# A change to a kernel

A Trainium2 kernel in raw Bass. Each change is traced through the code before it is run; then its result is given, and at the end why.

## The inputs

From the reference program:

~~~python
D_MODEL = 1024
BATCH = 1
SEQ = 256
DEPTH = 1
D_CONV = D_MODEL
CONV_WIDTH = 3
N_HEADS = 16
HEAD_DIM = 64
D_ATTN = N_HEADS * HEAD_DIM
ATTN_PATTERNS = ((128, 1), (512, 4), (2048, 16))
QB = 128
IN_COLS = 4 * D_CONV + 4 * D_ATTN + 2 * D_MODEL
EPS = 1e-6
DEPTH_2 = 2
N_MEM = 256
MAIN_W = 3 * D_MODEL // 4
N_HEADS_2 = MAIN_W // HEAD_DIM
MEM_HEADS = 4
MEM_W = D_MODEL - MAIN_W
MEM_HEAD_DIM = MEM_W // MEM_HEADS
MIX_W = MAIN_W + MEM_W
NSA_KV_HEADS = 1
NSA_KV_W = NSA_KV_HEADS * HEAD_DIM
CMP_LEN = 32
CMP_STRIDE = 16
CMP_HIDDEN = 4 * HEAD_DIM
SLC_BLOCK = 64
SLC_TOPK = 16
WINDOW = 512
NSA_Q_CHUNK = 64
FORCE_SCORE = 1.0e4
MOBA_BLOCK = 256
MOBA_TOPK = 3
MOBA_Q_CHUNK = 8
REL_BUCKETS = 32
REL_MAX_DIST = 128
D_FF = 2816
CONV_W = 3
N_A = DEPTH_2 // 2
N_B = DEPTH_2 - N_A
ALPHA = (2.0 * DEPTH_2) ** 0.25
BETA = (8.0 * DEPTH_2) ** -0.25
LN_EPS = 1e-5
NEG_INF = -1e30
TINY = 1e-30
A_IN = sum(A_IN_SIZES)
B_IN_SIZES = (MAIN_W, MEM_W)
B_IN = sum(B_IN_SIZES)
def setup_inputs(seed=0):
    out = dict(first_inputs(seed))
    for name, value in second_inputs(seed + 1).items():
        if name != "x":
            out[name + "_2"] = value
    return out
def setup_inputs(seed=0):
    import zlib
    import numpy as np
    out = dict(_drawn_inputs(seed))
    spreads = {}
    factors = {'norm_g': 3.77,
     'b_merge': 8.0,
     'final_g': 2.834,
     'a_cmp_pe_k_2': 8.0,
     'a_cmp_w1_k_2': 3.04,
     'a_cmp_w2_k_2': 3.168,
     'a_cmp_pe_v_2': 5.93,
     'a_w_mem_kv_2': 2.859,
     'b_w_mem_kv_2': 2.878,
     'ffn_conv_b_2': 8.0}
    for name, (base, spread) in spreads.items():
        noise = np.random.default_rng([zlib.crc32(name.encode()), seed]).standard_normal(out[name].shape)
        drawn = base * np.exp(spread * noise) if base else spread * noise
        out[name] = jnp.asarray(drawn.astype(out[name].dtype))
    for name, factor in factors.items():
        out[name] = (out[name] * factor).astype(out[name].dtype)
    return out
~~~

## The kernel

This version passes the check below. Parts that the changes do not touch are left out, as marked.

~~~python
from contextlib import ExitStack
import numpy as np
import concourse.bass as bass
from concourse import mybir
F32 = mybir.dt.float32
F32R = mybir.dt.float32r
BF16 = mybir.dt.bfloat16
ALU = mybir.AluOpType
ACT = mybir.ActivationFunctionType
AX = mybir.AxisListType
P = 128
T = 256
NT = T // P
D = 1024
KT = D // P
DH = 64
PAIRS1 = 8
PAIRS2 = 6
NCMP = 15
CMP_STRIDE, CMP_LEN = 16, 32
CMP = 16
FT = 2816 // P
EPS_RMS, EPS_LN = 1e-6, 1e-5
ALPHA = 4.0 ** 0.25
# ... lines 25 to 27 left out
BIASW = 384
RELW = 512
CAUSAL = P + T
RING = 3
PER1 = 9
B_FIRST = KT
B_MIX = B_FIRST + PAIRS1 * PER1
B_KM0 = B_MIX + 3 * KT
B_NSA = B_KM0 + 2
# ... lines 37 to 39 left out
B_KM = B_ROWS0 + KT
B_FFN0 = B_KM + 2
B_VM = B_FFN0 + 3 * FT
B_MOBA = B_VM + 2
B_QK = B_MOBA + PAIRS2
B_ROWS1 = B_QK + 2 * PAIRS2 + 2
B_FFN1 = B_ROWS1 + KT
N_BLOCKS = B_FFN1 + 3 * FT
# ... lines 48 to 53 stand in the diff
def cmp_block(n):
    return B_CMP + n + n // 2
def pair_at(n):
    return B_CMP + 3 * n + 2 if n < CMP_BLOCKS // 2 else B_CMP + CMP_BLOCKS + n
def slot_of(b):
    return b % RING
class Chain:
    def __init__(self, engine, sem, per=0):
        self.engine, self.sem, self.per, self.n, self.i = engine, sem, per, 0, 0
# ... lines 63 to 70 left out
def build_program(nc, a):
    ctx = ExitStack()
    with ctx:
# ... lines 74 to 77 left out
        bank = [ctx.enter_context(nc.psum_tensor(f"bank{n}", [P, 512], F32)) for n in range(4)]
# ... lines 79 to 82 left out
        wh = [sb(f"wh{n}", [P, KT, P], F32R) for n in range(RING)]
        wl = [sb(f"wl{n}", [P, KT, P], F32R) for n in range(RING)]
        x_tok = sb("x_tok", [P, NT, D])
        z = sb("z", [P, NT, D])
        xh = sb("xh", [P, KT, T], F32R)
        xl = sb("xl", [P, KT, T], F32R)
        gb = sb("gb", [P, 2, D])
        gbt = sb("gbt", [P, 10, KT])
# ... lines 91 to 95 left out
        memh = sb("memh", [P, KT, T], F32R)
        meml = sb("meml", [P, KT, T], F32R)
# ... lines 98 to 100 left out
        bias = sb("bias", [P, 2, BIASW])
# ... lines 102 to 142 left out
        xf = pt[:, :, :, :].rearrange("p b a (s t) -> p (b a s) t", s=2)
# ... lines 144 to 151 left out
        split_h, split_l, used = sem("split_h"), sem("split_l"), sem("used")
# ... lines 153 to 156 left out
        dchf = [sem("dve_ffn0"), sem("dve_ffn1")]
        rel_ps, rel_sb, rel_out = sem("rel_ps"), sem("rel_sb"), sem("rel_out")
        mem_in, mem_h, mem_l = sem("mem_in"), sem("mem_h"), sem("mem_l")
        out_done, seen = sem("out_done"), sem("scores_seen")
# ... lines 161 to 167 stand in the diff
            for nm in norms:
                S[nm, what] = one
        x_in, gb_in = [sem(f"x_in{t}") for t in range(NT)], sem("gb_in")
        def turned_x(nm, k):
            bk = bank[(0 if nm in ("n0", "n3") else 4) + k // 2]
            return bk[:, (k % 2) * T:(k % 2 + 1) * T]
        def norm_wait(engine, nm, what, count):
            before = norms.index(nm) - first_norm.get(what, 0)
            engine.wait_ge(S[nm, what], before * per_norm[what] + count)
        for ph in ("p1", "p3", "p5", "pm3", "pm5"):
            for what in ("s", "max", "exp", "prob", "turned", "pt_act", "pt_dve", "o", "oh", "ol"):
# ... lines 179 to 189 left out
        for what in ("blk", "blkh", "blkl", "hid_out", "hid_in", "hid", "w2", "cmp", "q", "gate", "gate_in",
                     "fill", "parts", "rg", "prob_pool"):
# ... lines 192 to 196 left out
        def _(sp):
# ... lines 198 to 202 left out
            sp.dma_start(gbt[:, :, :], a["gains_t"]).then_inc(gains_in, 16)
            for b in range(RING):
                load(b, slot_of(b))
# ... lines 206 to 216 left out
            for b in range(N_BLOCKS // RING * RING, N_BLOCKS):
                sp.wait_ge(split_l, b - RING + 1)
                load(b, slot_of(b))
            for t in range(NT):
                norm_wait(sp, "n5", "z", t + 1)
# ... lines 222 to 224 left out
        def _(pool):
# ... lines 226 to 228 left out
            pool.affine_select(out=ident[:, :], in_=ident[:, :], compare_op=ALU.not_equal, fill=1.0,
# ... lines 230 to 232 left out
            def rstd(nm, t, eps):
                norm_wait(pool, nm, "var", t + 1)
# ... lines 235 to 238 left out
            def load_gb(gain, shift):
                pool.dma_start(gb[:, 0, :], gain.partition_broadcast(P)).then_inc(gb_in, 16)
                if shift is not None:
                    pool.dma_start(gb[:, 1, :], shift.partition_broadcast(P)).then_inc(gb_in, 16)
            def tail(nm, shift):
                pool.wait_ge(gb_in, 16 + 32 * (norms.index(nm) - 1))
                for t in range(NT):
                    norm_wait(pool, nm, "z", t + 1)
                    last = pool.tensor_tensor(x_tok[:, t, :], z[:, t, :], gb[:, 0, :], ALU.mult)
                    if shift:
                        chain.link(last)
                        last = pool.tensor_tensor(x_tok[:, t, :], x_tok[:, t, :], gb[:, 1, :], ALU.add)
# ... lines 251 to 256 stand in the diff
            def alibi(i):
                if not isinstance(i, int) or i:
                    pool.wait_ge(S["p1", "max"], i * 4)
                pool.dma_start(bias[:, :, 0:T], a["alibi"][bass.ds(i, 1)].rearrange(
# ... lines 261 to 279 left out
            def relative(ph, i, per):
                if i > 0:
                    pool.wait_ge(S[ph, "max"], i * per)
                pool.dma_start(bias[:, :, :], skewed_rows(i)).then_inc(S[ph, "bias_in"], 16)
# ... lines 284 to 288 left out
            pool.tensor_tensor(meml[:, :, :], memf[:, :, :], memh[:, :, :].bitcast(F32), ALU.subtract
                               ).then_inc(mem_l, 1)
            for t in range(NT):
                rstd("n1", t, EPS_RMS)
            low_odd("n1")
            tail("n1", False)
            norm_wait(pool, "n1", "x", 2)
# ... lines 296 to 311 left out
            for nm, g, b, row in (("n2", "ln2_g_2", "ln2_b_2", 0),
                                  ("n3", "ln1_g_2", "ln1_b_2", 1),
                                  ("n4", "ln2_g_2", "ln2_b_2", 1)):
# ... lines 315 to 318 left out
                norm_wait(pool, nm, "x", 2)
                load_gb(a[g][row], a[b][row])
                if nm == "n3":
# ... lines 322 to 327 left out
        def _(act):
            chain = Chain(act, ach)
            def make_high(slot, loads):
                act.wait_ge(landed[slot], loads * 16)
                act.activation(wh[slot][:, :, :], raw[slot][:, :, :], ACT.Copy).then_inc(split_h, 1)
            def refill(i, b, per=RING):
                if isinstance(i, int) and b + per * i + RING >= N_BLOCKS:
                    return
                act.wait_ge(used, i * per + (b + 1))
                make_high(slot_of(b), i * (per // RING) + ((b + RING) // RING + 1))
            def norm_var(nm, centred):
                for t in range(NT):
                    norm_wait(act, nm, "mean" if centred else "sum", t + 1)
                    if t:
                        norm_wait(act, nm, "var", t)
                    act.activation(sq[:, :], (z if nm != "n0" else x_tok)[:, t, :], ACT.Square,
# ... lines 344 to 366 stand in the diff
                    cols = s384(t) if causal else slice(t * T, (t + 1) * T)
                    src = sc[:, branch, h, cols] if causal else bank[h][:, cols]
                    act.activation(to[:, branch, h, cols], src, ACT.Exp, bias=mx[:, c:c + 1], scale=-1.0,
                                   accum_out=den[:, c:c + 1]).then_inc(S[ph, "exp"], 1)
# ... lines 371 to 380 left out
            act.activation(bmh[:, :, :], bm[:, :, :], ACT.Copy, scale=0.5).then_inc(ach, 1)
# ... lines 382 to 385 left out
            act.wait_ge(used, B_FIRST)
            act.activation(v_all[:, 1, :], ysum[1][:, :], ACT.Copy).then_inc(v_up[0], 1)
            refill(0, KT - 1)
            def first(i):
                def made(p):
                    act.wait_ge(used, i * PER1 + (B_FIRST + p + 1))
# ... lines 392 to 394 left out
                act.activation(q_s[:, :], bank[0][:, 0:T], ACT.Copy, scale=-0.125
# ... lines 396 to 398 left out
                act.activation(k_s[:, :], bank[1][:, 0:T], ACT.Copy).then_inc(S["p1", "free_act"], 1)
                again(1)
                made(2)
                act.activation(t_a[:, :], bank[2][:, 0:T], ACT.Copy).then_inc(S["p1", "free_act"], 1)
# ... lines 403 to 410 left out
                act.wait_ge(S["p1", "turned"], i * 2 + 1)
                act.activation(pt[:, 0, 0, 0:CAUSAL], bank[5][:, 0:CAUSAL], ACT.Copy
                               ).then_inc(S["p1", "pt_act"], 1)
                made(5)
                act.activation(t_c[:, :], bank[2][:, 0:T], ACT.Tanh, scale=0.5).then_inc(S["p1", "tz"], 1)
                again(5)
                made(6)
                act.activation(t_d[:, :], bank[0][:, 0:T], ACT.Tanh, scale=0.5).then_inc(S["p1", "ta"], 1)
# ... lines 419 to 423 left out
                act.activation(gates[:, 0, bass.ds(i, 1), :], bank[1][:, 0:T].unsqueeze(1), ACT.Tanh,
                               scale=0.5, bias=bmh[:, 0, bass.ds(i, 1)]).then_inc(S["p1", "free_act"], 1)
# ... lines 426 to 430 left out
                act.activation(gates[:, 1, bass.ds(i, 1), :], bank[2][:, 0:T].unsqueeze(1), ACT.Tanh,
                               scale=0.5, bias=bmh[:, 1, bass.ds(i, 1)]).then_inc(S["p1", "free_act"], 1)
# ... lines 433 to 436 left out
            def merge(i, buf=0):
                act.wait_ge(S["p2", "m"], i + 1)
                act.activation(mh[:, buf, :], t_c[:, :], ACT.Copy, scale=0.5).then_inc(S["p2", "mh"], 1)
# ... lines 440 to 443 left out
            for n in range(2):
                part = slice(n * KT // 2, (n + 1) * KT // 2)
                act.activation(memh[:, part, :], memf[:, part, :], ACT.Copy).then_inc(mem_h, 1)
# ... lines 447 to 457 left out
            def memory_keys(b):
                act.wait_ge(used, b + 2)
                for n in range(2):
                    act.activation(km[:, n, :], bank[2 + n][:, 0:T], ACT.Copy).then_inc(kv_free, 1)
# ... lines 462 to 467 left out
            def pt_evac(ph, want, dst, src):
                act.wait_ge(S[ph, "turned"], want)
                act.activation(dst, src, ACT.Copy).then_inc(S[ph, "pt_act"], 1)
# ... lines 471 to 495 left out
            act.wait_ge(used, b + 1)
            refill(0, b)
            act.wait_ge(used, b + 2)
            act.activation(ks2[0:DH, CMP:], bank[1][0:DH, 0:T], ACT.Copy).then_inc(S["p3", "free_act"], 1)
            act.activation(ks2[DH:P, CMP:], bank[1][0:DH, 0:T], ACT.Copy).then_inc(S["p3", "free_act"], 1)
            act.activation(kw2[0:DH, :], bank[1][DH:P, 0:T], ACT.Copy).then_inc(S["p3", "free_act"], 1)
            act.activation(kw2[DH:P, :], bank[1][DH:P, 0:T], ACT.Copy).then_inc(S["p3", "free_act"], 1)
            act.wait_ge(S["p3", "blk"], 1)
            act.activation(blkh[:, :, :, :], blk[:, :, :, :], ACT.Copy).then_inc(S["p3", "blkh"], 1)
# ... lines 505 to 507 left out
            act.activation(t_c[:, 72:144], t_c[:, 0:72], ACT.Tanh, scale=0.5).then_inc(S["p3", "free_act"], 1)
            refill(0, b + 3)
            def queries(i):
                n = QUERY_BLOCK[i]
                act.wait_ge(used, pair_at(n) + 1)
# ... lines 513 to 527 left out
            act.activation(ks2[0:DH, 0:CMP], bank[3][0:DH, 128:144], ACT.Copy).then_inc(S["p3", "cmp"], 1)
            act.activation(ks2[DH:P, 0:CMP], bank[3][0:DH, 128:144], ACT.Copy).then_inc(S["p3", "cmp"], 1)
            act.activation(vc[:, :], bank[3][0:16, 192:256], ACT.Copy).then_inc(S["p3", "cmp"], 1)
# ... lines 531 to 534 left out
            def compressed_exps(i):
                act.wait_ge(S["p3", "max"], i * 12 + 12)
                for h in range(2):
                    for t in range(NT):
                        c = 8 + 2 * h + t
                        act.activation(prc[i % 2][:, h, t, 0:NCMP], scc[:, h, t, 0:NCMP], ACT.Exp,
                                       bias=mx[:, c:c + 1], scale=-1.0, accum_out=den[:, c:c + 1]
# ... lines 542 to 546 left out
            norm_wait(act, "n1", "x", 2)
# ... lines 548 to 573 left out
            def ffn(ph, layer, b0):
                def base(i):
                    act.activation(t_a[:, :], bank[0][:, 0:T], ACT.Identity,
                                   bias=convf[:, layer, bass.ds(i, 1), 3], scale=convf[:, layer, bass.ds(i, 1), 2]
# ... lines 578 to 581 left out
                def high(i, buf=0):
                    act.wait_ge(S[ph, "m"], i + 1)
                    act.activation(mh[:, buf, :], t_c[:, :], ACT.Copy).then_inc(S[ph, "mh"], 1)
                act.wait_ge(used, b0 + 1)
# ... lines 586 to 590 left out
                def body(i):
                    bb = b0 + 2
                    act.wait_ge(used, i * RING + (bb + 1))
# ... lines 594 to 599 left out
                    else:
                        refill(i, bb + 1)
                        act.wait_ge(used, i * RING + (bb + 3))
# ... lines 603 to 612 left out
            act.wait_ge(used, B_VM + 2)
# ... lines 614 to 617 left out
            act.wait_ge(used, B_QK)
            norm_wait(act, "n3", "x", 2)
            act.activation(v_all[:, 1, 0:512], bank[6][:, :], ACT.Copy).then_inc(v_up[1], 1)
            refill(0, B_QK - 1)
            def moba(i):
                b = B_QK + 2 * i
                act.wait_ge(used, b + 1)
                act.activation(q_s[:, :], bank[0][:, 0:T], ACT.Copy, scale=-0.125
                               ).then_inc(S["p5", "free_act"], 1)
                refill(0, b)
                act.wait_ge(used, b + 2)
                act.activation(k_s[:, :], bank[1][:, 0:T], ACT.Copy).then_inc(S["p5", "free_act"], 1)
# ... lines 630 to 640 left out
            for n in range(2):
                act.wait_ge(used, b + 1 + n)
                act.activation(qall[:, PAIRS2 + n, :], bank[n][:, 0:T], ACT.Copy, scale=-0.125
# ... lines 644 to 651 left out
            norm_var("n4", True)
            norm_high("n4", 6, 7)
            refill(0, B_FFN1 - 1)
            ffn("f1", 1, B_FFN1)
            norm_var("n5", True)
        @block.vector
        def _(dve):
            chain = Chain(dve, dch)
            def make_low(slot, count):
                dve.wait_ge(split_h, count)
                dve.tensor_tensor(wl[slot][:, :, :], raw[slot][:, :, :], wh[slot][:, :, :].bitcast(F32),
                                  ALU.subtract).then_inc(split_l, 1)
            def refill(i, b, per=RING):
                if isinstance(i, int) and b + per * i + RING >= N_BLOCKS:
                    return
                make_low(slot_of(b), i * per + (b + RING + 1))
            def low(dst, src, high, s):
# ... lines 669 to 675 stand in the diff
                                          ).then_inc(S[nm, "xf"], 1)
                    else:
# ... lines 678 to 693 stand in the diff
                for t in range(NT):
                    if t == 0:
                        norm_wait(dve, nm, "half", 1)
                    else:
                        dve.wait_ge(used, last_block + 1)
                    ins = dve.scalar_tensor_tensor(out=z[:, t, :], in0=x_tok[:, t, :], scalar=alpha,
                                                   in1=ysum[t][:, :], op0=ALU.mult, op1=ALU.add,
                                                   accum_out=st[:, t:t + 1])
                    if centred:
                        chain.link(ins)
                        dve.tensor_scalar(st[:, 4 + t:5 + t], st[:, t:t + 1], -1.0 / D, None,
# ... lines 705 to 710 stand in the diff
                        norm_wait(dve, nm, "mean", t + 1)
                        dve.scalar_tensor_tensor(out=x_tok[:, t, :], in0=z[:, t, :], scalar=st[:, 4 + t:5 + t],
                                                 in1=gb[:, 0, :], op0=ALU.add, op1=ALU.mult
                                                 ).then_inc(S[nm, "off"], 1)
                    for t in range(NT):
                        norm_wait(dve, nm, "off", t + 1)
                        norm_wait(dve, nm, "rstd", t + 1)
                        dve.scalar_tensor_tensor(out=x_tok[:, t, :], in0=x_tok[:, t, :],
                                                 scalar=st[:, 10 + t:11 + t], in1=gb[:, 1, :],
                                                 op0=ALU.mult, op1=ALU.add).then_inc(S[nm, "z"], 1)
                    return
                for t in range(NT):
                    norm_wait(dve, nm, "rstd", t + 1)
                    if centred:
                        norm_wait(dve, nm, "mean", t + 1)
                        dve.tensor_scalar(z[:, t, :], z[:, t, :], st[:, 4 + t:5 + t],
                                          st[:, 10 + t:11 + t], ALU.add, ALU.mult).then_inc(S[nm, "z"], 1)
                    else:
                        norm_wait(dve, nm, "sum", t + 1)
                        dve.tensor_scalar(z[:, t, :], z[:, t, :], st[:, 10 + t:11 + t], None,
                                          ALU.mult).then_inc(S[nm, "z"], 1)
                    if t == NT - 1:
                        for b in fill:
                            refill(0, b)
            def score_min(ph, branch, h, src, guard, lead=0, turned=True):
                dve.sem_inc(seen, 1)
                for t in range(NT):
                    c = branch * 4 + h * 2 + t
                    keys = slice(P, T) if t == 0 else slice(0, T)
                    add = bias[:, h, keys]
                    if turned:
                        add = bias[:, h, BIASW - keys.stop:BIASW - keys.start][:, ::-1]
# ... lines 743 to 761 left out
            for t in range(NT):
                norm_wait(dve, "n0", "rstd", t + 1)
# ... lines 764 to 771 left out
            dve.wait_ge(used, B_FIRST)
# ... lines 773 to 777 left out
            def first(i):
                def made(p):
                    dve.wait_ge(used, i * PER1 + (B_FIRST + p + 1))
# ... lines 781 to 811 left out
                dve.wait_ge(S["p1", "turned"], i * 2 + 2)
# ... lines 813 to 843 left out
            def part_c(i, b):
                dve.wait_ge(used, b)
# ... lines 846 to 850 left out
            def part_a(i, b, buf=0):
                dve.wait_ge(used, b)
# ... lines 853 to 863 left out
            part_c(0, B_MIX + 1)
            refill(0, B_MIX)
            part_a(0, B_MIX + 2)
            refill(0, B_MIX + 1)
            with dve.Fori(0, KT - 2) as i:
                part_c(i + 1, i * RING + (B_MIX + 3))
                refill(i, B_MIX + 2)
                refill(i, B_MIX + 3)
                part_a(i + 1, i * RING + (B_MIX + 5))
                refill(i, B_MIX + 4)
            part_c(KT - 1, B_KM0 - 3)
# ... lines 875 to 882 stand in the diff
                for h in range(2):
                    dve.wait_ge(S[ph, "s"], 2 * j + h + 1)
                    dve.tensor_reduce(mx[:, 2 * h:2 * h + 2],
                                      bank[h][:, :].rearrange("p (t c) -> p t c", t=NT), AX.X, ALU.min
# ... lines 887 to 892 left out
            def finish(ph, r0):
                def transposed(j):
                    dve.wait_ge(S[ph, "turned"], 2 * j + 2)
# ... lines 896 to 898 left out
                refill(0, r0)
                refill(0, r0 + 1)
                if ph != "pm3":
                    transposed(0)
                refill(0, r0 + 2)
                o_low(ph, 0, PAIRS2, 2)
                memory_softmax(ph, 1)
                memory_probs(ph, 1)
                refill(0, r0 + 3)
                refill(0, r0 + 4)
# ... lines 909 to 915 stand in the diff
            for s in range(2):
                for par in range(2):
                    src = bank[0][s * DH:(s + 1) * DH, 0:T].rearrange("p (n l) -> p l n", l=16)
                    for lo in range(2):
# ... lines 920 to 931 left out
            dve.wait_ge(used, b + 4)
# ... lines 933 to 940 left out
            def filler(i):
                n = FILL_BLOCK[i]
                bk = bank[PAIR_BANK[n]]
                dve.wait_ge(used, pair_at(n) + 1)
                if i < 2:
                    dve.tensor_scalar(qall[:, PAIRS2 + i, :], bk[:, 0:T], -0.125, None, ALU.mult
                                      ).then_inc(S["p3", "fill"], 1)
                elif i == 3:
                    dve.tensor_copy(vm[:, :, :], bk[:, :].rearrange("p (t c) -> p t c", t=NT)
                                    ).then_inc(S["p3", "fill"], 1)
                refill(0, pair_at(n))
            def branch_mins(i):
# ... lines 953 to 957 left out
                for h in range(2):
                    for t in range(NT):
# ... lines 960 to 962 left out
                        dve.tensor_tensor_reduce(
                            scc[:, h, t, 0:NCMP], bank[h][:, (CMP + P) * t:(CMP + P) * t + NCMP],
                            bias[:, h, last_at:BIASW - first_key:CMP_STRIDE][:, ::-1],
# ... lines 966 to 981 left out
            for n in range(4):
                refill(0, cmp_block(2 * n))
                if n == 3:
                    dve.wait_ge(used, cmp_block(2 * n + 1) + 1)
# ... lines 986 to 998 left out
            def nsa(i):
# ... lines 1000 to 1004 left out
                for h in range(2):
                    dve.wait_ge(S["p3", "turned"], i * 5 + (3 + h))
# ... lines 1007 to 1010 left out
                dve.wait_ge(S["p3", "turned"], i * 5 + 5)
# ... lines 1012 to 1018 left out
                    refill(0, pair_at(QUERY_BLOCK[i + 4]))
                elif i < 4:
                    filler(i)
                o_low("p3", i, i, 7)
# ... lines 1023 to 1029 stand in the diff
                cf = Chain(dve, dchf[layer], 1)
                def taps(i):
                    cf.begin(i)
                    dve.wait_ge(S[ph, "base"], i + 1)
# ... lines 1034 to 1040 left out
                def gated(i, b, buf=0):
                    dve.wait_ge(used, b)
# ... lines 1043 to 1047 left out
                refill(0, b0)
                gated(0, b0 + 2)
                refill(0, b0 + 1)
                def body(i):
                    taps(i + 1)
                    refill(i, b0 + 2)
                    if isinstance(i, int):
                        gated(i + 1, i * RING + (b0 + 4), 1)
                        refill(i, b0 + 3)
# ... lines 1057 to 1068 stand in the diff
                refill(0, B_MOBA + n)
            dve.wait_ge(used, B_QK)
            norm_wait(dve, "n3", "x", 2)
            dve.tensor_copy(v_all[:, 0, 0:512], bank[5][:, :]).then_inc(v_up[1], 1)
# ... lines 1073 to 1075 left out
            def moba(i):
                b = B_QK + 2 * i
                refill(0, b)
                if i:
                    dve.wait_ge(S["p5", "turned"], 2 * i)
# ... lines 1081 to 1096 left out
            dve.wait_ge(S["p5", "turned"], 2 * PAIRS2)
            dve.tensor_copy(pt[:, 0, 1, 0:CAUSAL], bank[6][:, 0:CAUSAL]).then_inc(S["p5", "pt_dve"], 1)
            memory_softmax("pm5", 0)
            refill(0, B_ROWS1 - 1)
# ... lines 1101 to 1107 stand in the diff
            norm_sum("n5", N_BLOCKS - 1, ALPHA, True, "n4")
        @block.tensor
        def _(pe):
            def stationary(slot, out, mov_h, mov_l):
                for k in range(KT):
                    pe.matmul(out, wh[slot][:, k, :], mov_h(k), start=k == 0, stop=False)
                    pe.matmul(out, wh[slot][:, k, :], mov_l(k), start=False, stop=False)
                    last = pe.matmul(out, wl[slot][:, k, :], mov_h(k), start=False, stop=k == KT - 1)
                last.then_inc(used, 1)
# ... lines 1117 to 1130 stand in the diff
                    for j in range(KT // 2):
                        k = part * KT // 2 + j
                        th, tl = sh[:, k, t * P:(t + 1) * P], sl[:, k, t * P:(t + 1) * P]
                        hw = wh[slot][:, 2 * j:2 * j + 2, :].rearrange("p k c -> p (k c)")
                        lw = wl[slot][:, 2 * j:2 * j + 2, :].rearrange("p k c -> p (k c)")
                        pe.matmul(out, th, hw, start=k == 0 and t == 0, stop=False)
                        pe.matmul(out, th, lw, start=False, stop=False)
                        last = pe.matmul(out, tl, hw, start=False, stop=k == KT - 1 and t == NT - 1)
                last.then_inc(used, 1)
            def x_ready(nm):
                def wait(k):
                    norm_wait(pe, nm, "xl_pool" if k % 2 else "xl_dve", k // 2 + 1)
                return wait
            def row(slot, th, tl, start, stop, half=None, bank7_read=None):
                for t in range(NT):
                    for n in range(2):
                        out = bank[4 + 2 * t + n][:, :]
                        if bank7_read is not None and t == n == 1:
                            pe.wait_ge(*bank7_read)
                        hw = wh[slot][:, 4 * n:4 * n + 4, :].rearrange("p k c -> p (k c)")
                        lw = wl[slot][:, 4 * n:4 * n + 4, :].rearrange("p k c -> p (k c)")
                        pe.matmul(out, th[:, t * P:(t + 1) * P], hw, start=start, stop=False)
                        pe.matmul(out, th[:, t * P:(t + 1) * P], lw, start=False, stop=False)
                        last = pe.matmul(out, tl[:, t * P:(t + 1) * P], hw, start=False, stop=stop)
                    if t == 0 and half is not None:
                        last.then_inc(half, 1)
                last.then_inc(used, 1)
            def ready(b):
                pe.wait_ge(split_l, b)
            def xm(k):
                return xh[:, k, :]
            def xml(k):
                return xl[:, k, :]
            def turn_x(nm, t):
                norm_wait(pe, nm, "z", t + 1)
                for k in range(KT):
                    ins = pe.transpose(turned_x(nm, k)[:, t * P:(t + 1) * P], z[:, t, k * P:(k + 1) * P], ident[:, :])
                    if t == NT - 1:
                        ins.then_inc(S[nm, "turned"], 1)
            def scores(outs, q, k, s, lead=0):
                for t in range(NT):
                    cols = slice(s384(t).start + lead * t, s384(t).stop + lead * (t + 1))
                    for h in range(2):
                        r = slice(h * DH, (h + 1) * DH)
                        last = pe.matmul(outs[h][:, cols], q[r, t * P:(t + 1) * P], k[r, 0:lead + (t + 1) * P],
                                         start=True, stop=True)
                        if t == NT - 1:
                            last.then_inc(s, 1)
            def turn_p(out, p, s):
                for c in range(3):
                    last = pe.transpose(out[:, c * P:(c + 1) * P], p[:, c * P:(c + 1) * P], ident[:, :])
                last.then_inc(s, 1)
# ... lines 1183 to 1204 left out
            def first(i):
# ... lines 1206 to 1208 left out
                for p, (kind, free, per, count) in enumerate(plan):
                    ready(i * PER1 + (B_FIRST + p + 1))
                    pe.wait_ge(free, i * per + count)
                    stationary(slot_of(B_FIRST + p), bank[p % 3][:, 0:T], xm, xml)
# ... lines 1213 to 1217 left out
                    if kind == "zc":
                        for h in range(2):
                            pe.wait_ge(S["p1", "prob"], i * 4 + (2 * h + 2))
                            turn_p(bank[5 + h], pr[:, 0, h, :], S["p1", "turned"])
# ... lines 1222 to 1238 left out
            ready(B_MIX + 1)
            mix(0, slot_of(B_MIX), bank[0])
            ready(B_MIX + 2)
            mix(1, slot_of(B_MIX + 1), bank[1])
            with pe.Fori(0, KT - 2) as i:
                ready(i * RING + (B_MIX + 3))
                pe.wait_ge(S["p2", "free_a"], i + 1)
                mix(0, slot_of(B_MIX + 2), bank[0])
                ready(i * RING + (B_MIX + 4))
                pe.wait_ge(S["p2", "ml"], i + 1)
                row(slot_of(B_MIX + 3), mh[:, 0, :], ml[:, 0, :], False, False)
                ready(i * RING + (B_MIX + 5))
                mix(1, slot_of(B_MIX + 4), bank[1])
            ready(B_KM0 - 3)
            pe.wait_ge(S["p2", "free_a"], KT - 1)
            mix(0, slot_of(B_KM0 - 4), bank[0])
            ready(B_KM0 - 2)
            pe.wait_ge(S["p2", "ml"], KT - 1)
            mix(1, slot_of(B_KM0 - 3), bank[1])
            ready(B_KM0 - 1)
            row(slot_of(B_KM0 - 2), mh[:, 0, :], ml[:, 0, :], False, False)
            ready(B_KM0)
# ... lines 1261 to 1270 stand in the diff
            fa, fd = S["p3", "free_act"], S["p3", "free_dve"]
            two_stationary(b, "n1")
            pe.wait_ge(kv_free, 2)
            for n in range(2):
                ready(b + n + 3)
                wide(slot_of(b + n + 2), n, bank[2], xh, xl)
            pe.wait_ge(S["p3", "blkl"], 1)
            def compress(n):
                s, q = n // 4, n % 4
                out = bank[3][0:16, s * T:(s + 1) * T]
                ready(cmp_block(n) + 1)
                sl = slot_of(cmp_block(n))
                for j in range(4):
                    l2 = 4 * q + j
                    hw = wh[sl][:, 2 * j:2 * j + 2, :].rearrange("p k c -> p (k c)")
                    lw = wl[sl][:, 2 * j:2 * j + 2, :].rearrange("p k c -> p (k c)")
                    pe.matmul(out, blkh[:, s, l2, :], hw, start=l2 == 0, stop=False)
                    pe.matmul(out, blkh[:, s, l2, :], lw, start=False, stop=False)
                    last = pe.matmul(out, blkl[:, s, l2, :], hw, start=False, stop=l2 == 15)
                last.then_inc(used, 1)
            def pair_block(n):
                ready(pair_at(n) + 1)
                bk = bank[PAIR_BANK[n]]
                if n >= 8:
                    wide(slot_of(pair_at(n)), n - 8, bk, memh, meml)
                else:
                    stationary(slot_of(pair_at(n)), bk[:, 0:T], xm, xml)
# ... lines 1298 to 1304 left out
            for s in range(2):
                for hf in range(2):
                    n = 2 * s + hf
                    last = pe.transpose(bank[3][:, n * 16:(n + 1) * 16], hid_rows[:, n * P:(n + 1) * P],
                                        ident[0:16, 0:16])
            last.then_inc(S["p3", "hid_in"], 1)
# ... lines 1311 to 1316 left out
            for hf in range(2):
                last = pe.matmul(bank[3][0:16, 192:256], hid[:, 1, hf, :], w2[:, 1, hf, :],
                                 start=hf == 0, stop=hf == 1)
            last.then_inc(S["p3", "w2"], 1)
# ... lines 1321 to 1339 left out
            pe.wait_ge(S["p3", "fill"], 1)
            pair_block(5)
            def memory_scores(ph, j):
                for t in range(NT):
                    for h in range(2):
                        r = slice(h * DH, (h + 1) * DH)
                        last = pe.matmul(bank[h][:, t * T:(t + 1) * T],
                                         qall[r, PAIRS2 + j, t * P:(t + 1) * P], km[r, j, :],
                                         start=True, stop=True)
                        if t == NT - 1:
                            last.then_inc(S[ph, "s"], 1)
            def nsa(i):
                if i + 1 < PAIRS2:
                    pair_scores(i + 1)
                else:
                    pe.wait_ge(S["p3", "max"], 12 * PAIRS2)
                    pe.wait_ge(S["p3", "fill"], 1)
# ... lines 1357 to 1360 left out
                if i == 0:
                    pe.wait_ge(S["p3", "fill"], 2)
# ... lines 1363 to 1366 left out
                else:
                    pe.wait_ge(S["p3", "fill"], 3)
# ... lines 1369 to 1375 left out
                for h in range(2):
                    for t in range(NT):
                        last = pe.transpose(bank[4][0:NCMP, h * T + t * P:h * T + (t + 1) * P],
                                            prc[i % 2][:, h, t, 0:NCMP], ident[:, :])
                last.then_inc(S["p3", "turned"], 1)
# ... lines 1381 to 1388 left out
                for h in range(2):
                    last = pv(h, lambda t: v_s[:, t, DH:P], pt[:, 1, h, :], False, True)
                last.then_inc(S["p3", "o"], 1)
            for i in range(PAIRS2):
                nsa(i)
            def memory_turn(ph, j):
                for h in range(2):
                    pe.wait_ge(S[ph, "prob"], 4 * j + 2 * h + 2)
                    for kk in range(NT):
                        for t in range(NT):
                            last = pe.transpose(bank[2 + h][:, (kk * NT + t) * P:(kk * NT + t + 1) * P],
                                                pr[:, 0, h, t * T + kk * P:t * T + (kk + 1) * P], ident[:, :])
                    last.then_inc(S[ph, "turned"], 1)
            def memory_out(ph, j):
                for h in range(2):
# ... lines 1404 to 1406 left out
                    for kk in range(NT):
                        last = pe.matmul(bank[2][h * DH:(h + 1) * DH, 0:T],
                                         vm[:, kk, j * P + h * DH:j * P + (h + 1) * DH],
                                         pt[:, 0, h, kk * T:(kk + 1) * T], start=kk == 0, stop=kk == 1)
                last.then_inc(S[ph, "o"], 1)
            def finish(ph, main, r0, half):
                def rows(*ks):
                    for k in ks:
                        ready(r0 + k + 1)
                        row(slot_of(r0 + k), oh[:, k, :], ol[:, k, :], k == 0, k == KT - 1,
# ... lines 1417 to 1434 left out
            pe.wait_ge(S["p3", "fill"], 3)
            finish("pm3", "p3", B_ROWS0, S["n2", "half"])
            memory_keys(B_KM, "n2")
            def ffn(ph, b0, nm):
                two_stationary(b0, nm)
                open_banks()
                with pe.Fori(0, FT - 2) as i:
                    ready(i * RING + (b0 + 3))
                    pe.wait_ge(S[ph, "free_a"], i + 1)
                    stationary(slot_of(b0 + 2), bank[0][:, 0:T], xm, xml)
                    ready(i * RING + (b0 + 4))
                    pe.wait_ge(S[ph, "ml"], i + 1)
                    row(slot_of(b0 + 3), mh[:, 0, :], ml[:, 0, :], False, False)
                    ready(i * RING + (b0 + 5))
                    stationary(slot_of(b0 + 4), bank[1][:, 0:T], xm, xml)
                b = b0 + 3 * FT - 4
                ready(b + 1)
                pe.wait_ge(S[ph, "free_a"], FT - 1)
                stationary(slot_of(b), bank[0][:, 0:T], xm, xml)
                ready(b + 2)
                pe.wait_ge(S[ph, "ml"], FT - 1)
                stationary(slot_of(b + 1), bank[1][:, 0:T], xm, xml)
                ready(b + 3)
                row(slot_of(b + 2), mh[:, 0, :], ml[:, 0, :], False, False)
                ready(b + 4)
                pe.wait_ge(S[ph, "ml"], FT)
# ... lines 1461 to 1470 stand in the diff
                for j in range(2):
                    k = 2 * n + j
                    x_ready("n3")(k)
                    hw = wh[slot_of(b)][:, 4 * j:4 * j + 4, :].rearrange("p k c -> p (k c)")
                    lw = wl[slot_of(b)][:, 4 * j:4 * j + 4, :].rearrange("p k c -> p (k c)")
                    for t in range(NT):
                        tok = slice(t * P, (t + 1) * P)
                        pe.matmul(bank[5 + t][:, :], xh[:, k, tok], hw, start=k == 0, stop=False)
                        pe.matmul(bank[5 + t][:, :], xh[:, k, tok], lw, start=False, stop=False)
                        last = pe.matmul(bank[5 + t][:, :], xl[:, k, tok], hw, start=False, stop=k == KT - 1)
                last.then_inc(used, 1)
            for n in range(2):
                b = B_MOBA + 4 + n
                ready(b + 1)
                wide(slot_of(b), n, bank[7], xh, xl)
            fa, fd = S["p5", "free_act"], S["p5", "free_dve"]
            def moba_turn(i):
                for h in range(2):
                    pe.wait_ge(S["p5", "prob"], i * 4 + (2 * h + 2))
                    turn_p(bank[5 + h], pr[:, 0, h, :], S["p5", "turned"])
            def moba_out(i):
# ... lines 1492 to 1495 left out
                for h in range(2):
                    last = pv(h, values(i, h), pt[:, 0, h, :], True, True)
                last.then_inc(S["p5", "o"], 1)
            def moba(i):
                b = B_QK + 2 * i
                for n in range(2):
                    ready(b + n + 1)
                    if i:
                        pe.wait_ge(fa, 2 * i - 1 + n)
                    stationary(slot_of(b + n), bank[n][:, 0:T], xm, xml)
# ... lines 1506 to 1517 left out
            for n in range(2):
                ready(b + n + 1)
# ... lines 1520 to 1533 left out
def _stream(v):
# ... lines 1535 to 1565 left out
    def wide(w):
        t = _columns(w, 0, T)
        return [t[:, n * 4:(n + 1) * 4] for n in range(t.shape[1] // 4)]
# ... lines 1569 to 1576 left out
    fill = [_columns(aw, qm), _columns(aw, qm + P)] + wide(kv_a[:, T:2 * T])
# ... lines 1578 to 1580 left out
        add(fill[FILL_BLOCK.index(n)] if n in FILL_BLOCK else _columns(aw, QUERY_BLOCK.index(n) * P))
# ... lines 1582 to 1666 left out
~~~

## The check

Each version is built for the chip and then run in the instruction-level simulator with its race detector on. The run must end, and the outputs must be finite and agree with the reference within bounds. A version can fail by a data race, a semaphore race, a deadlock, NaN or inf, wrong values, a read of memory that it has not written, or a refusal by the build. The simulator fills memory that was never written with NaN and refuses most reads of bytes that still belong to an earlier tile.

## Change 1, to the kernel above

~~~diff
--- before.py
+++ after.py
@@ -48,6 +48,7 @@
 QUERY_BLOCK = (0, 1, 3, 5, 6, 7)
 FILL_BLOCK = (2, 4, 8, 9)
 PAIR_BANK = (5, 6, 4, 5, 6, 4, 6, 6, 6, 6)
+FETCHED = (4, 5, 0, 1, 6, 7, 2, 3)
 WARM_SETUP = 12
 WARM_PAIR = 6
 WARM_SCORES = 4
@@ -161,7 +162,7 @@
         S = {}
         norms = ["n0", "n1", "n2", "n3", "n4", "n5"]
         per_norm = {"sum": 2, "mean": 2, "var": 2, "rstd": 2, "z": 2, "x": 2, "half": 1, "off": 2,
-                    "turned": KT, "xf": 6, "xf_act": 2, "xh": KT, "xl_dve": 4, "xl_pool": 4}
+                    "turned": KT, "xf": KT, "xh": KT, "xl_dve": 4, "xl_pool": 4}
         first_norm = {"sum": 1, "mean": 2, "x": 1, "half": 1, "off": 5}
         for what in per_norm:
             one = sem(f"norm_{what}")
@@ -251,6 +252,7 @@
                     last.then_inc(S[nm, "x"], 1)
             def low_odd(nm):
                 for k in range(1, KT, 2):
+                    norm_wait(pool, nm, "xf", FETCHED.index(k) + 1)
                     norm_wait(pool, nm, "xh", k + 1)
                     pool.tensor_tensor(xl[:, k, :], xf[:, k, :], xh[:, k, :].bitcast(F32), ALU.subtract
                                        ).then_inc(S[nm, "xl_pool"], 1)
@@ -344,23 +346,14 @@
                                    bias=st[:, 4 + t:5 + t] if centred else 0.0,
                                    accum_out=st[:, 6 + t:7 + t]).then_inc(S[nm, "var"], 1)
             def norm_high(nm, g, b):
-                def high(k):
-                    if k < 6:
-                        norm_wait(act, nm, "xf", k + 1)
+                for k in range(KT):
+                    if k < 4:
+                        norm_wait(act, nm, "turned", k // 2 * 2 + 2)
+                        act.activation(xh[:, k, :], turned_x(nm, k), ACT.Identity, scale=gbt[:, g, k:k + 1],
+                                       bias=0.0 if b is None else gbt[:, b, k:k + 1]).then_inc(S[nm, "xh"], 1)
                     else:
-                        norm_wait(act, nm, "xf_act", k - 5)
-                    act.activation(xh[:, k, :], xf[:, k, :], ACT.Copy).then_inc(S[nm, "xh"], 1)
-                for k in range(4):
-                    high(k)
-                norm_wait(act, nm, "turned", KT)
-                for k in (6, 7):
-                    if k == 7:
-                        high(4)
-                    act.activation(xf[:, k, :], turned_x(nm, k), ACT.Identity,
-                                   scale=gbt[:, g, k:k + 1], bias=0.0 if b is None else gbt[:, b, k:k + 1]
-                                   ).then_inc(S[nm, "xf_act"], 1)
-                for k in range(5, KT):
-                    high(k)
+                        norm_wait(act, nm, "xf", FETCHED.index(k) + 1)
+                        act.activation(xh[:, k, :], xf[:, k, :], ACT.Copy).then_inc(S[nm, "xh"], 1)
             def exps(ph, branch, h, causal=True, to=pr):
                 for t in range(NT):
                     c = branch * 4 + h * 2 + t
@@ -669,7 +662,10 @@
                 dve.tensor_tensor(dst, src, high, ALU.subtract).then_inc(s, 1)
             def norm_x(nm, g, b, between=None):
                 def fetch(k):
-                    norm_wait(dve, nm, "turned", k // 2 * 2 + 2)
+                    if k < 4:
+                        norm_wait(dve, nm, "xh", k // 2 * 2 + 2)
+                    else:
+                        norm_wait(dve, nm, "turned", k // 2 * 2 + 2)
                     ps = turned_x(nm, k)
                     if b is None:
                         dve.tensor_scalar(xf[:, k, :], ps, gbt[:, g, k:k + 1], None, ALU.mult
@@ -678,16 +674,19 @@
                         dve.tensor_scalar(xf[:, k, :], ps, gbt[:, g, k:k + 1], gbt[:, b, k:k + 1],
                                           ALU.mult, ALU.add).then_inc(S[nm, "xf"], 1)
                 def low_even(k):
+                    norm_wait(dve, nm, "xf", FETCHED.index(k) + 1)
                     norm_wait(dve, nm, "xh", k + 1)
                     low(xl[:, k, :], xf[:, k, :], xh[:, k, :].bitcast(F32), S[nm, "xl_dve"])
-                for k in range(0, 6, 2):
+                for k in FETCHED[:4]:
                     fetch(k)
-                    fetch(k + 1)
+                low_even(0)
+                if between is not None:
+                    between()
+                for k in FETCHED[4:]:
+                    fetch(k)
+                for k in (2, 4, 6):
                     low_even(k)
-                    if k == 0 and between is not None:
-                        between()
-                low_even(6)
-            def norm_sum(nm, last_block, alpha, centred, x_from, fill=()):
+            def norm_sum(nm, last_block, alpha, centred, x_from, fill=(), soon=None):
                 fill = list(fill)
                 if x_from:
                     norm_wait(dve, x_from, "x", 2)
@@ -705,6 +704,8 @@
                                           ALU.mult).then_inc(S[nm, "mean"], 1)
                     else:
                         ins.then_inc(S[nm, "sum"], 1)
+                if soon is not None:
+                    refill(0, soon)
                 if nm == "n5":
                     dve.wait_ge(gb_in, 16 + 32 * 4)
                     for t in range(NT):
@@ -875,8 +876,7 @@
             refill(KT - 2, B_MIX + 2)
             part_a(KT - 1, B_KM0 - 2, 1)
             refill(KT - 2, B_MIX + 3)
-            refill(KT - 2, B_MIX + 4)
-            norm_sum("n1", B_KM0 - 1, 1.0, False, None, fill=[B_KM0 - 1, B_KM0])
+            norm_sum("n1", B_KM0 - 1, 1.0, False, None, fill=[B_KM0 - 1, B_KM0], soon=B_KM0 - 2)
             norm_x("n1", 1, None)
             refill(0, B_KM0 + 1)
             def memory_softmax(ph, j):
@@ -909,7 +909,6 @@
                 transposed(1)
                 refill(0, r0 + 5)
                 o_low(ph, 1, PAIRS2 + 1, 2)
-                refill(0, r0 + 6)
             b = B_NSA
             dve.wait_ge(used, b + 1)
             chain.link(dve.memset(blk[:, :, :, :], 0.0))
@@ -1023,7 +1022,7 @@
             for i in range(PAIRS2):
                 nsa(i)
             finish("pm3", B_ROWS0)
-            norm_sum("n2", B_KM - 1, ALPHA, True, "n1", fill=[B_KM - 1, B_KM])
+            norm_sum("n2", B_KM - 1, ALPHA, True, "n1", fill=[B_KM - 1, B_KM], soon=B_KM - 2)
             norm_x("n2", 2, 3)
             refill(0, B_KM + 1)
             def ffn(ph, layer, b0):
@@ -1057,12 +1056,12 @@
                     else:
                         refill(i, b0 + 3)
                         gated(i + 1, i * RING + (b0 + 5))
-                    refill(i, b0 + 4)
+                        refill(i, b0 + 4)
                 with dve.Fori(0, FT - 2) as i:
                     body(i)
                 body(FT - 2)
             ffn("f0", 0, B_FFN0)
-            norm_sum("n3", B_VM - 1, ALPHA, True, "n2", fill=[B_VM - 1, B_VM])
+            norm_sum("n3", B_VM - 1, ALPHA, True, "n2", fill=[B_VM - 1, B_VM], soon=B_VM - 2)
             norm_x("n3", 4, 5)
             refill(0, B_VM + 1)
             for n in range(PAIRS2 - 1):
@@ -1101,7 +1100,7 @@
             o_low("p5", PAIRS2 - 1, PAIRS2 - 1, 7)
             memory_probs("pm5", 0)
             finish("pm5", B_ROWS1)
-            norm_sum("n4", B_FFN1 - 1, ALPHA, True, "n3")
+            norm_sum("n4", B_FFN1 - 1, ALPHA, True, "n3", soon=B_FFN1 - 2)
             norm_x("n4", 6, 7)
             refill(0, B_FFN1 - 1)
             ffn("f1", 1, B_FFN1)
@@ -1117,14 +1116,17 @@
             def two_stationary(b, nm):
                 ready(b + 2)
                 for k in range(KT):
-                    x_ready(nm)(k)
+                    norm_wait(pe, nm, "xh", k + 1)
                     for n in range(2):
                         out, s = bank[n][:, 0:T], slot_of(b + n)
                         pe.matmul(out, wh[s][:, k, :], xh[:, k, :], start=k == 0, stop=False)
-                        pe.matmul(out, wh[s][:, k, :], xl[:, k, :], start=False, stop=False)
-                        last = pe.matmul(out, wl[s][:, k, :], xh[:, k, :], start=False, stop=k == KT - 1)
-                        if k == KT - 1:
-                            last.then_inc(used, 1)
+                        pe.matmul(out, wl[s][:, k, :], xh[:, k, :], start=False, stop=False)
+                for n in range(2):
+                    for k in range(KT):
+                        x_ready(nm)(k)
+                        last = pe.matmul(bank[n][:, 0:T], wh[slot_of(b + n)][:, k, :], xl[:, k, :],
+                                         start=False, stop=k == KT - 1)
+                    last.then_inc(used, 1)
             def wide(slot, part, bk, sh, sl):
                 for t in range(NT):
                     out = bk[:, t * T:(t + 1) * T]
@@ -1261,10 +1263,13 @@
             pe.wait_ge(S["p2", "ml"], KT)
             row(slot_of(B_KM0 - 1), mh[:, 1, :], ml[:, 1, :], False, True, S["n1", "half"])
             def memory_keys(b, nm):
-                for n in range(2):
+                def keys(n):
                     ready(b + n + 1)
                     stationary(slot_of(b + n), bank[2 + n][:, 0:T], lambda k: memh[:, k, :], lambda k: meml[:, k, :])
-                    turn_x(nm, n)
+                keys(0)
+                turn_x(nm, 0)
+                turn_x(nm, 1)
+                keys(1)
             pe.wait_ge(mem_l, 1)
             memory_keys(B_KM0, "n1")
             b = B_NSA
@@ -1461,10 +1466,12 @@
                 row(slot_of(b + 3), mh[:, 1, :], ml[:, 1, :], False, True, S["n3", "half"])
             ffn("f0", B_FFN0, "n2")
             norm_wait(pe, "n3", "mean", 1)
-            for n in range(2):
-                ready(B_VM + n + 1)
-                wide(slot_of(B_VM + n), n, bank[4], memh, meml)
-                turn_x("n3", n)
+            ready(B_VM + 1)
+            wide(slot_of(B_VM), 0, bank[4], memh, meml)
+            turn_x("n3", 0)
+            turn_x("n3", 1)
+            ready(B_VM + 2)
+            wide(slot_of(B_VM + 1), 1, bank[4], memh, meml)
             for n in range(4):
                 b = B_MOBA + n
                 ready(b + 1)
~~~

### Trace

1. The hunks, in order:
- `FETCHED` is added, a permutation of 0..7.
- `per_norm`: "xf" goes from 6 to 8, and "xf_act" is dropped.
- Pool `low_odd` gains an "xf" wait.
- ACT `norm_high` writes `xh[0..3]` straight from PSUM and copies `xh[4..7]` from `xf`.
- DVE `fetch` and `low_even` get new waits and a new order, covering all eight `xf` slices.
- `norm_sum` gains `soon`. One refill each is moved from the mix tail, from `finish` and from the last `ffn` body.
- PE `two_stationary` is split into an `xh` pass and an `xl` pass.
- `memory_keys` and the n3 `wide` pair turn both token tiles before the second block.

2. Counts of "xf". DVE now fetches `FETCHED[:4]` and then `FETCHED[4:]`, which gives 8 increments per norm and matches `"xf": KT`. For n1 the base is 8, for n5 it would be 40. Count per slice: k=4 is 1, 5 is 2, 0 is 3, 1 is 4, 6 is 5, 7 is 6, 2 is 7, 3 is 8. Pool waits 4, 8, 2, 6 for k=1, 3, 5, 7. ACT waits 1, 2, 5, 6 for k=4..7. Each wait names a slice already written. Every printed use of "xf_act" is removed.

3. Do ACT and DVE wait on each other in a ring?
- ACT k=0,1 wait `turned` 2; k=2,3 wait 4.
- DVE fetches 4,5 on `turned` 6, then 0,1 on `xh` 2, then runs `low_even(0)` on `xf` 3 and `xh` 1.
- ACT k=4,5 need `xf` 1 and 2, already given. ACT k=6,7 need `xf` 5 and 6; DVE fetches 6,7 on `turned` 8.
- DVE fetches 2,3 on `xh` 4, then takes the lows 2, 4, 6.

No ring is found. `between()` is entered with `xl_dve` at 1 as before, and with more of `xf` done.

4. PSUM bank conflicts. The Trainium skill's PSUM page says two engines on one bank and quadrant collide, reads included. With base 0 or 4, ACT reads the first bank, then the second. DVE reads the third (k=4,5), then the first only after `xh` reaches 2, when both ACT reads of that bank are complete. It then reads the fourth, and the second after `xh` 4. PE raises `turned` only at t=1, so 2, 4, 6, 8 mark whole banks finished, and PE has moved to a later bank. No pair meets.

5. Is the direct `xh` from ACT consistent with `xf` from DVE? ACT rounds scale and bias once, while DVE may differ in the last bits. The low part is computed as `xf - xh` from the real `xh`, so it absorbs that difference. The two-part operand still sums to `xf`.

6. Old readers of `xh`, `xl` and `xf`. ACT writes `xh[0]` after `turned` 2. The earlier users of `xh` on PE precede the transposes, and the tensor page says matmuls complete in program order. Old DVE and Pool lows fed `xl_dve`/`xl_pool`, on which PE waited. `xf` is a view of `pt`; its first write waits for `turned` 6, after the old PE reads of `pt`. The next `pt` writers follow `used` from matmuls that needed all the lows.

7. Does ACT see `gbt` loaded for n0? In the old code ACT first used `gbt` at k=6, after waiting on "xf" from DVE, itself a `gbt` reader. Now k=0 waits only for `turned`. `sp.dma_start(gbt...).then_inc(gains_in, 16)` names the semaphore, but the waits on `gains_in` are in lines left out. ACT also reads `bm`, so a load wait must exist on ACT, possibly the same one. The printed lines do not settle it, and it remains a risk.

8. Moved refills.
- Mix: `refill(6, B_MIX + 4)` is block B_MIX+22 = B_KM0-2, slot (B_MIX+1)%3 both ways, wait B_KM0+2 both ways.
- `finish`: r0+6 is B_KM-2 for rows0 and B_FFN1-2 for rows1, both passed as `soon`.
- ffn0 tail: b0+4+60 = b0+64 = B_VM-2. For ffn1 that call returned early, since b0+67 is at least N_BLOCKS.

The order `soon`, then `fill` (-1, 0) keeps `split_l` sequential.

9. Can the later `soon` starve PE before the sum? The last row block B_KM0-1 needs `split_l` B_KM0, made by the refill of B_KM0-4. `keys(0)` needs B_KM0+1, made by the refill of B_KM0-3. Only `keys(1)` needs `soon`. In `finish`, block r0+7 is made by refill r0+4. In ffn0, block b0+65 is made by the refill of b0+62. The sum finishes without `soon`. The ACT side had to issue that high split before `norm_var`, because DVE used to wait for it before the sum, so it is available.

10. Turning both tiles before the second keys block. `turn_x(nm, 1)` waits z 2, which needs var 2 and rstd 2; none of the printed chain needs `keys(1)`. DVE's fill refill of B_KM0 needs `used` B_KM0+1, given by `keys(0)`. `keys(1)` writes bank 3 while n1/n2 turned data are in banks 4..7. z 1 follows both sums on DVE, so the `ysum` banks are free.

11. For n3 the transposes write banks 0..3 and the `wide` pair accumulates in bank 4. Part 0 starts at k=0, t=0, part 1 stops at k=7, t=1. The intervening transposes do not touch bank 4, so its written bits survive.

12. `two_stationary`, first pass. At k=0 it starts bank 0 and bank 1 separately, then adds both `xh` products up to k=7. The second pass adds eight `xl` products to bank 0, increments `used`, then does the same for bank 1. All three product sets are present, each bank starts once, and every reader of slot b precedes its `used`. The `xh` waits run 1..8. ACT needs only DVE fetches to reach 8, and those do not depend on `used`.

13. PE reaching banks 0 and 1 before the lows: their former readers on DVE and ACT precede z or `xh`. Turned data for n1, n2 and n4 are in banks 4..7. `open_banks()` follows `xl_dve` 4, after all fetches, and `xh` 8. For n0 and n3, PE's early blocks go to banks above 3 as far as printed; the later bank 0 writers follow all the lows.

14. Weighing: the counts, slots, bank turns and accumulation all close. The riskiest new access is ACT's PSUM read beside DVE's, closed by `norm_wait(dve, nm, "xh", k // 2 * 2 + 2)`. The residual is the unseen `gains_in` wait, which would give a data race. The forecast is that the version passes.

Verdict before the run: it passes the check (chance of passing: 79 in 100).

### Result

The version passed the check. It also gave the right result on a Trainium2 chip.

## Why change 1 passed

A near version failed with a data race:

~~~text
PsumBankConflict: PSUM bank conflict (core 0): Activation READ(bank0) and the earlier DVE READ(bank0) both use PSUM bank 0, partitions 0-31, and nothing orders them: the earlier instruction is DVE instruction #10 and engine Activation is only synchronized with DVE instructions through #7.
[cut]
~~~

From that version to this one (the hunks that bear on the fault; one other is left out):

~~~diff
--- before.py
+++ after.py
@@ -49,4 +49,5 @@
 FILL_BLOCK = (2, 4, 8, 9)
 PAIR_BANK = (5, 6, 4, 5, 6, 4, 6, 6, 6, 6)
+FETCHED = (4, 5, 0, 1, 6, 7, 2, 3)
 WARM_SETUP = 12
 WARM_PAIR = 6
@@ -347,7 +348,11 @@
             def norm_high(nm, g, b):
                 for k in range(KT):
-                    norm_wait(act, nm, "turned", k // 2 * 2 + 2)
-                    act.activation(xh[:, k, :], turned_x(nm, k), ACT.Identity, scale=gbt[:, g, k:k + 1],
-                                   bias=0.0 if b is None else gbt[:, b, k:k + 1]).then_inc(S[nm, "xh"], 1)
+                    if k < 4:
+                        norm_wait(act, nm, "turned", k // 2 * 2 + 2)
+                        act.activation(xh[:, k, :], turned_x(nm, k), ACT.Identity, scale=gbt[:, g, k:k + 1],
+                                       bias=0.0 if b is None else gbt[:, b, k:k + 1]).then_inc(S[nm, "xh"], 1)
+                    else:
+                        norm_wait(act, nm, "xf", FETCHED.index(k) + 1)
+                        act.activation(xh[:, k, :], xf[:, k, :], ACT.Copy).then_inc(S[nm, "xh"], 1)
             def exps(ph, branch, h, causal=True, to=pr):
                 for t in range(NT):
@@ -658,5 +663,8 @@
             def norm_x(nm, g, b, between=None):
                 def fetch(k):
-                    norm_wait(dve, nm, "turned", k // 2 * 2 + 2)
+                    if k < 4:
+                        norm_wait(dve, nm, "xh", k // 2 * 2 + 2)
+                    else:
+                        norm_wait(dve, nm, "turned", k // 2 * 2 + 2)
                     ps = turned_x(nm, k)
                     if b is None:
@@ -667,12 +675,16 @@
                                           ALU.mult, ALU.add).then_inc(S[nm, "xf"], 1)
                 def low_even(k):
+                    norm_wait(dve, nm, "xf", FETCHED.index(k) + 1)
                     norm_wait(dve, nm, "xh", k + 1)
                     low(xl[:, k, :], xf[:, k, :], xh[:, k, :].bitcast(F32), S[nm, "xl_dve"])
-                for k in range(0, KT, 2):
+                for k in FETCHED[:4]:
                     fetch(k)
-                    fetch(k + 1)
+                low_even(0)
+                if between is not None:
+                    between()
+                for k in FETCHED[4:]:
+                    fetch(k)
+                for k in (2, 4, 6):
                     low_even(k)
-                    if k == 0 and between is not None:
-                        between()
             def norm_sum(nm, last_block, alpha, centred, x_from, fill=(), soon=None):
                 fill = list(fill)
~~~

In the passing version the risk is two engines reading one bank of turned data.

In the near version, `norm_high` on ACT and `fetch` on DVE both waited only for `norm_wait(..., nm, "turned", k // 2 * 2 + 2)` and then both read `turned_x(nm, k)`. Nothing ordered these reads. The message reports exactly that kind of pair in bank 0: Activation READ against the earlier DVE READ, DVE instruction #10, with ACT synchronized only through #7. That #10 is a `fetch` of k=0 or 1 in norm n0 is likely; the message names no line.

This version splits the work. For k<4 ACT reads PSUM first, and DVE waits on `norm_wait(dve, nm, "xh", k // 2 * 2 + 2)`: `xh` 2 means both ACT reads of the first bank are complete, and `xh` 4 covers the second. For k of 4 and above only DVE reads PSUM, and ACT copies from `xf` after `FETCHED.index(k) + 1`. Starting `FETCHED` with 4 and 5 gives DVE the third bank while ACT has the first.

The deciding rule comes from the message and from the Trainium skill's PSUM page, which counts reads against reads as a collision in one bank and quadrant. The kernel before the change kept the reads apart too: DVE read k=0..5, and ACT read only k=6,7.

The trace in hindsight. Step 4 decided the case: it gave ACT the first and second banks, gave DVE the third and fourth, and closed the shared ones with `xh` 2 and `xh` 4. Its counts and those of steps 2, 8 and 9 recount correctly.

Step 7 rested on left-out `gains_in` waits, and its "a load wait must exist on ACT" was a guess. The pass under the race detector settles that doubt for the version as built, though not which line carries the order. Steps 6 and 13 also leaned partly on unprinted `pt` accesses and early PE blocks, and the pass with its chip run supports them.

To carry over. When a change lets a second engine read a PSUM bank that another engine already reads, check for a semaphore between the two reads themselves, because a shared wait on the producer leaves read against read unordered.
